# A change to a kernel

A Trainium2 kernel in raw Bass. Each change is traced through the code before it is run; then its result is given, and at the end why.

## The inputs

From the reference program:

~~~python
D_MODEL = 1024
BATCH = 1
SEQ = 256
DEPTH = 2
N_A_LAYERS = (DEPTH + 1) // 2
N_B_LAYERS = DEPTH // 2
N_DENSE = (DEPTH + 1) // 2
N_MOE = DEPTH // 2
MLA_HEADS = 8
QK_NOPE = 128
QK_ROPE = 64
V_HEAD = 128
Q_LORA = 384
KV_LORA = 256
ROPE_THETA = 10000.0
Q_BLOCK = 128
SWA_HEADS = 16
SWA_KV_HEADS = 2
SWA_HEAD_DIM = 64
WINDOW = 128
BLOCK = 128
REL_BUCKETS = 32
REL_MAX_DIST = 128
D_FF = 2816
N_EXPERTS = 8
TOP_K = 2
D_FF_EXPERT = 3584
EPS = 1e-6
NEG_INF = -1e30
kernel_name = "yoco_mla_swa_sink_t5_moe_trunk"
_drawn_inputs = setup_inputs
def setup_inputs(seed: int = 0) -> dict:
    key = jax.random.key(seed)
    ks = iter(jax.random.split(key, 40))
    f32 = jnp.float32
    def w(shape, fan_in):
        return jax.random.normal(next(ks), shape, f32) * (fan_in ** -0.5)
    def gain(shape):
        return 1.0 + 0.1 * jax.random.normal(next(ks), shape, f32)
    def small(shape, s=0.02):
        return s * jax.random.normal(next(ks), shape, f32)
    x = jax.random.normal(next(ks), (BATCH, SEQ, D_MODEL), f32)
    offset = jax.random.randint(next(ks), (BATCH, 1), 0, 1024, dtype=jnp.int32)
    positions = (offset + jnp.arange(SEQ, dtype=jnp.int32)[None, :]).astype(jnp.int32)
    kvw = SWA_KV_HEADS * SWA_HEAD_DIM
    return {
        "x": x,
        "positions": positions,
        "mla_w_in": w((N_A_LAYERS, D_MODEL, Q_LORA + KV_LORA + QK_ROPE), D_MODEL),
        "mla_g_q": gain((N_A_LAYERS, Q_LORA)),
        "mla_g_kv": gain((N_A_LAYERS, KV_LORA)),
        "mla_w_uq": w((N_A_LAYERS, Q_LORA, MLA_HEADS * (QK_NOPE + QK_ROPE)), Q_LORA),
        "mla_w_ukv": w((N_A_LAYERS, KV_LORA, MLA_HEADS * (QK_NOPE + V_HEAD)), KV_LORA),
        "mla_w_o": w((N_A_LAYERS, MLA_HEADS * V_HEAD, D_MODEL), MLA_HEADS * V_HEAD),
        "kv_g": gain((D_MODEL,)),
        "kv_w": w((D_MODEL, 2 * kvw), D_MODEL),
        "kv_b": small((2 * kvw,)),
        "swa_w_q": w((N_B_LAYERS, D_MODEL, SWA_HEADS * SWA_HEAD_DIM), D_MODEL),
        "swa_b_q": small((N_B_LAYERS, SWA_HEADS * SWA_HEAD_DIM)),
        "swa_sinks": small((N_B_LAYERS, SWA_HEADS), 0.5),
        "swa_w_o": w((N_B_LAYERS, SWA_HEADS * SWA_HEAD_DIM, D_MODEL), SWA_HEADS * SWA_HEAD_DIM),
        "swa_b_o": small((N_B_LAYERS, D_MODEL)),
        "rel_bias": small((REL_BUCKETS, SWA_HEADS), 0.5),
        "g_attn": gain((DEPTH, D_MODEL)),
        "g_ffn": gain((DEPTH, D_MODEL)),
        "ffn_w_gate": w((N_DENSE, D_MODEL, D_FF), D_MODEL),
        "ffn_w_up": w((N_DENSE, D_MODEL, D_FF), D_MODEL),
        "ffn_w_down": w((N_DENSE, D_FF, D_MODEL), D_FF),
        "moe_w_router": w((N_MOE, D_MODEL, N_EXPERTS), D_MODEL),
        "moe_w_gate": w((N_MOE, N_EXPERTS, D_MODEL, D_FF_EXPERT), D_MODEL),
        "moe_w_up": w((N_MOE, N_EXPERTS, D_MODEL, D_FF_EXPERT), D_MODEL),
        "moe_w_down": w((N_MOE, N_EXPERTS, D_FF_EXPERT, D_MODEL), D_FF_EXPERT),
        "g_final": gain((D_MODEL,)),
    }
def setup_inputs(seed=0):
    import zlib
    import numpy as np
    out = dict(_drawn_inputs(seed))
    spreads = {}
    factors = {'swa_b_q': 5.837, 'swa_sinks': 7.107}
    for name, (base, spread) in spreads.items():
        noise = np.random.default_rng([zlib.crc32(name.encode()), seed]).standard_normal(out[name].shape)
        drawn = base * np.exp(spread * noise) if base else spread * noise
        out[name] = __import__('jax').numpy.asarray(drawn.astype(out[name].dtype))
    for name, factor in factors.items():
        out[name] = (out[name] * factor).astype(out[name].dtype)
    return out
~~~

## The kernel

This version passes the check below. Parts that the changes do not touch are left out, as marked.

~~~python
from contextlib import ExitStack
import numpy as np
import concourse.bass as bass
from concourse import mybir
ALU = mybir.AluOpType
ACT = mybir.ActivationFunctionType
AX = mybir.AxisListType
F32 = mybir.dt.float32
F32R = mybir.dt.float32r
BF16 = mybir.dt.bfloat16
I32 = mybir.dt.int32
U32 = mybir.dt.uint32
P = 128
D = 1024
KD = D // P
S = 256
TT = S // P
# ... lines 18 to 23 left out
AH, KVH, HD = 16, 2, 64
G = AH // KVH
# ... lines 26 to 31 left out
NE, DFE = 8, 3584
# ... lines 33 to 36 left out
SLOTS = 96
NARROW = 64
REST = SLOTS - NARROW
SWEEPS = -(-S // SLOTS)
ITEMS_MAX = NE * SWEEPS
# ... lines 42 to 45 left out
LAPS = 16
FIRST_AT = 12
C_ID, C_TRI, C_ONE, C_MLA, C_WIN, C_IOTA = 0, 128, 256, 384, 768, 1024
C_E8 = C_IOTA + SLOTS
C_THR = C_E8 + NE
C_INV = C_THR + 1
# ... lines 52 to 58 stand in the diff
C2 = float(np.float32(np.round((TWO_PI - 6.28125) * 2 ** 20) / 2 ** 20))
C3 = float(np.float32(TWO_PI - 6.28125 - np.round((TWO_PI - 6.28125) * 2 ** 20) / 2 ** 20))
PI_LO = float(np.nextafter(np.float32(np.pi), np.float32(0)))
def constants():
    c = np.zeros((P, C_N), np.float32)
    r = np.arange(P)
# ... lines 65 to 72 left out
    c[:, C_IOTA:C_IOTA + SLOTS] = np.arange(SLOTS)
    c[:, C_E8:C_E8 + NE] = np.arange(NE)
# ... lines 75 to 81 left out
class Semaphores:
    def __init__(self, sem):
# ... lines 84 to 86 left out
        self.smalls_loaded = sem("smalls_loaded")
# ... lines 88 to 104 left out
        self.rstd_ready = sem("rstd_ready")
        self.xn_ready = sem("xn_ready")
        self.xT_mm = sem("xT_mm")
        self.xT_ready = sem("xT_ready")
# ... lines 109 to 166 left out
        self.esink_ready = sem("esink_ready")
        self.sp_ready = sem("sp_ready")
        self.spT_mm = sem("spT_mm")
        self.spT_ready = sem("spT_ready")
        self.spv_mm = sem("spv_mm")
# ... lines 172 to 177 stand in the diff
        self.gate_exp = sem("gate_exp")
        self.route_cum_mm = sem("route_cum_mm")
        self.counts_ready = sem("counts_ready")
        self.piece_landed = [sem("piece_landed%d" % n) for n in range(LAPS)]
        self.ahead_loaded = sem("ahead_loaded")
        self.gu_read = sem("gu_read")
        self.gu_mm = sem("gu_mm")
        self.sg_ready = sem("sg_ready")
        self.hh_ready = sem("hh_ready")
        self.tr_mm = sem("tr_mm")
        self.hhT_ready = sem("hhT_ready")
        self.down_mm = sem("down_mm")
        self.y_ready_a = sem("y_ready_a")
        self.y_ready_v = sem("y_ready_v")
# ... lines 192 to 197 stand in the diff
        self.sgt_mm = sem("sgt_mm")
        self.sgt_ready = sem("sgt_ready")
        self.scat_mm = sem("scat_mm")
        self.h_added = sem("h_added")
def build(nc, x, positions, w_in, g_q, g_kv, w_uq, w_ukv, w_o, kv_g, kv_w, kv_b, swa_w_q, swa_b_q,
          swa_sinks, swa_w_o, swa_b_o, rel_bias, g_attn, g_ffn, f_gate, f_up, f_down, w_router,
          e_gate, e_up, e_down, g_final, consts, out):
    with ExitStack() as ctx:
# ... lines 206 to 212 left out
        ps = ctx.enter_context(nc.psum_tensor("ps", [P, 8, 512], F32))
# ... lines 214 to 217 left out
        xn = sb("xn", [P, TT, D])
        xT = sb("xT", [P, KD, S])
        xT2 = sb("xT2", [P, KD, S])
        arena = sb("arena", [P, 12288])
        cst = sb("cst", [P, C_N])
        vecs = sb("vecs", [V_N, P])
        vecT = sb("vecT", [P, V_N])
        pos_i = sb("pos_i", [P, TT], I32)
        pos_f = sb("pos_f", [P, TT])
        stat = sb("stat", [P, 16])
        wr = sb("wr", [P, KD, NE])
# ... lines 229 to 233 left out
        slots = sb("slots", [P, TT, ITEMS_MAX + 1])
        gates = sb("gates", [P, TT, ITEMS_MAX + 1])
        rt = sb("rt", [P, TT, 72])
        ridx = sb("ridx", [P, TT, 8], U32)
        ident = cst[:, C_ID:C_ID + P]
# ... lines 239 to 287 left out
        SWO_BANK = (5, 3, 0, 1)
        T_BANK = ((6, 7, 6), (0, 1, 2))
        GATHER_BANK, DOWN_BANK = 4, 6
# ... lines 291 to 295 left out
        grow = carve(D)
# ... lines 297 to 302 left out
        sel = carve(TT * SLOTS, "p (t n) -> p t n", t=TT)
        selg = carve(TT * SLOTS, "p (t n) -> p t n", t=TT)
        sgt = carve(TT * P, "p (t n) -> p t n", t=TT)
        xgT = carve(KD * SLOTS, "p (k n) -> p k n", k=KD)
# ... lines 307 to 435 left out
        def _(sp):
            for t, landed in enumerate((s.x_loaded0, s.x_loaded1)):
                sp.dma_start(h[:, t, :], x[0, t * P:(t + 1) * P, :]).then_inc(landed, 16)
            loads = [
                (vecs[V_GA0:V_GA0 + 8, :], g_attn[0].rearrange("(k n) -> k n", n=P)),
                (vecs[V_GF0:V_GF0 + 8, :], g_ffn[0].rearrange("(k n) -> k n", n=P)),
                (vecs[V_GA1:V_GA1 + 8, :], g_attn[1].rearrange("(k n) -> k n", n=P)),
                (vecs[V_KVG:V_KVG + 8, :], kv_g.rearrange("(k n) -> k n", n=P)),
                (vecs[V_GQ:V_GQ + 3, :], g_q[0].rearrange("(k n) -> k n", n=P)),
                (vecs[V_GKV:V_GKV + 2, :], g_kv[0].rearrange("(k n) -> k n", n=P)),
# ... lines 446 to 451 stand in the diff
            for dst, src in loads:
                sp.dma_start(dst, src, allow_slow_non_contiguous=dst.dtype == I32).then_inc(s.smalls_loaded, 16)
            for n, (name, src, k, cols, _, _) in enumerate(stream):
                old = earlier_fill(n, slot_of[n])
                if old is not None:
                    sp.wait_ge(stream[old][4], stream[old][5])
                sp.dma_start(w_of(name), src).then_inc(slot_landed[slot_of[n]], 16)
# ... lines 459 to 463 left out
            def room_for(i, m, first):
                if m < LAPS:
                    if not first:
                        sp.wait_ge(s.down_mm, i * (2 * TILES) + (last_down_row(m + 2 * LAPS) + 2 - 2 * TILES))
# ... lines 468 to 477 left out
                if k < KD - 1:
                    sp.wait_ge(s.gu_read, i * (2 * KD - 2) + (half * (KD - 1) + k + 2))
                else:
                    sp.wait_ge(s.gu_mm, i * 8 + (4 * half + 5))
# ... lines 482 to 504 left out
        def _(pool):
            more = [
# ... lines 507 to 515 left out
            def rstd(dst, src, n=1):
                done[0] += 1
                pool.wait_ge(s.ms_ready, done[0])
                nc.gpsimd.tensor_tensor(stat[:, dst:dst + n], stat[:, src:src + n], cst[:, C_MH:C_MH + n], ALU.pow).then_inc(s.rstd_ready, 1)
# ... lines 520 to 524 left out
            for dst, src in more:
                pool.dma_start(dst, src).then_inc(s.biasrows_loaded, 16)
# ... lines 527 to 537 left out
            pool.dma_start(bo_row, swa_b_o[0:1, :].to_broadcast([P, D])).then_inc(s.rel_loaded, 16)
            pool.dma_start(grow, g_ffn[1:2, :].to_broadcast([P, D])).then_inc(s.rel_loaded, 16)
            pool.wait_ge(s.rel_loaded, 16 * 10)
            pool.wait_ge(s.xn_ready, 6)
            for t in range(TT):
                nc.gpsimd.tensor_tensor(h[:, t, :], h[:, t, :], bo_row, ALU.add).then_inc(s.bo_added, 1)
            rstd_rows()
            pool.wait_ge(s.swo_mm, 4)
            pool.dma_start(gfin, g_final.rearrange("(a n) -> a n", a=1).to_broadcast([P, D])).then_inc(s.rel_loaded, 16)
            pool.wait_ge(s.ahead_loaded, 32)
            pool.wait_ge(s.gu_read, 2)
# ... lines 549 to 552 left out
        def _(act):
            def squares(t):
                act.activation(xn[:, t, :], h[:, t, :], ACT.Square, accum_out=stat[:, t:t + 1]).then_inc(s.ssq_ready, 1)
# ... lines 556 to 560 left out
            act.copy(vecT[:], ps[:, 0, 0:V_N]).then_inc(s.vecT_ready, 1)
# ... lines 562 to 564 left out
            for t in range(TT):
                act.wait_ge(s.latq_mm, t + 1)
                act.activation(cq[:, t, :], ps[:, 4 + t, 0:QL], ACT.Square, accum_out=stat[:, t:t + 1]).then_inc(s.ssq_ready, 1)
            for t in range(TT):
                act.wait_ge(s.latkv_mm, t + 1)
                act.activation(ckv[:, t, :], ps[:, 6 + t, 0:KVL], ACT.Square, accum_out=stat[:, 6 + t:7 + t]).then_inc(s.ssq_ready, 1)
            for u in range(8):
                if u == 2:
# ... lines 573 to 576 left out
                    act.copy(krT, ps[:, 1, 0:S]).then_inc(s.krT_ready, 1)
                act.wait_ge(s.qk_mm, u + 1)
                dst = qT if u < 4 else kT
                act.copy(dst[:, 2 * (u % 4):2 * (u % 4) + 2, :], ps[:, QK_BANK[u], :].rearrange("p (k n) -> p k n", k=2)).then_inc(s.qk_ready, 1)
            for n in range(4):
                t, half = n // 2, n % 2
                act.wait_ge(s.ukv_v_mm, n + 1)
                act.copy(v_rows[:, t, half * 512:(half + 1) * 512], ps[:, n, :]).then_inc(s.v_ready, 1)
            for i in range(MH + 1):
# ... lines 586 to 592 left out
                if i >= 1:
# ... lines 594 to 596 left out
                    act.copy(pT[:, (i - 1) % 2, :], ps[:, 4 + (i - 1) % 2, 0:3 * P]).then_inc(s.pT_ready, 1)
            def w_hi_part(q):
# ... lines 599 to 602 left out
                act.copy(hi, w).then_inc(s.whi_ready, 1)
            w_hi_part(0)
            w_hi_part(1)
            for t in range(TT):
                act.wait_ge(s.h_attn0, 2 * t + 2)
                squares(t)
                for b in range(2):
                    act.wait_ge(s.xg_ready, 2 * t + b + 1)
                    act.copy(xT_hi[:, 4 * b:4 * b + 4, t * P:(t + 1) * P], x_gained(t, b)).then_inc(s.xhi_ready, 1)
            for q in range(2, NU + 2):
# ... lines 613 to 622 left out
                for c, t in rows_T_of(q - 2):
# ... lines 624 to 626 left out
                    act.copy(hidden_T_place(fhhT_hi, c, t), hidden_T_bank(c, t)).then_inc(s.fhhT_hi_ready, 1)
# ... lines 628 to 632 left out
            for t in range(TT):
                act.wait_ge(s.sv_mm, t + 1)
                act.copy(sv[:, t, :], ps[:, 7 if t == 0 else 5, 0:P]).then_inc(s.sv_ready, 1)
            def sq_evac(u):
                act.wait_ge(s.sq_mm, u + 1)
                for j in range(2):
                    g = 2 * u + j
                    act.activation(sqT[:, g, :], ps[:, Q_BANK[u], j * S:(j + 1) * S], ACT.Identity, bias=gcol(V_BQ, g)).then_inc(s.sq_ready, 1)
# ... lines 641 to 648 left out
            def spT_evac(i):
# ... lines 650 to 652 left out
                act.copy(spT[:, i % 2, :], ps[:, i % 2, 0:3 * P]).then_inc(s.spT_ready, 1)
            def swa_out(i):
# ... lines 655 to 657 left out
                act.copy(soT[part:part + 64, 4 * v + g // 2, :], ps[part:part + 64, 6 + i % 2, 0:S]).then_inc(s.soT_ready, 1)
# ... lines 659 to 680 left out
            for t in range(TT):
                act.wait_ge(s.h_attn1, 2 * t + 2)
                squares(t)
            act.wait_ge(s.gate_arg, 1)
            act.activation(rt[:, :, 49:50], rt[:, :, 48:49], ACT.Exp).then_inc(s.gate_exp, 1)
            def silu_part(i, n, narrow):
                c, a = n % 4, n % 2
                act.wait_ge(s.gu_mm, i * 8 + (n + 2))
                act.wait_ge(s.hh_ready, i * 8 + max(n - 1, 0) + 1)
                if narrow:
# ... lines 691 to 694 left out
                act.activation(sg[64:SLOTS, a, :], ps[SLOTS:P, c, 0:CH], ACT.Silu).then_inc(s.sg_ready, 1)
            def hhT_evac(i, half, n, narrow):
                act.wait_ge(s.tr_mm, i * 6 + (3 * half + n + 2))
                m = NARROW if narrow else SLOTS
                j0, j1 = GROUPS[n]
                src = ps[:, T_BANK[half][n], 0:(j1 - j0) * SLOTS].rearrange("p (j n) -> p j n", j=j1 - j0)
                act.copy(hhT[:, half, j0:j1, 0:m], src[:, :, 0:m]).then_inc(s.hhT_ready, 1)
            act.sem_inc(s.sg_ready, 1)
# ... lines 703 to 708 stand in the diff
            items = act.value_load(n_items[0:1, 0:1], min_val=NE, max_val=ITEMS_MAX)
            def act_item(i, narrow):
                act.wait_ge(s.sgt_mm, i + 2)
                act.copy(sgt[0:SLOTS].rearrange("p t n -> p (t n)"), ps[0:SLOTS, 7, 0:S]).then_inc(s.sgt_ready, 1)
                for half in range(2):
                    for c in range(4):
                        silu_part(i, 4 * half + c, narrow)
                    for n in range(3):
                        hhT_evac(i, half, n, narrow)
                act.wait_ge(s.gath_mm, i + 3)
                act.copy(xgT[:, 4:8, :].rearrange("p k n -> p (k n)"), ps[:, GATHER_BANK + 1, 0:4 * SLOTS]).then_inc(s.xgT_ready_a, 1)
                act.wait_ge(s.down_mm, i * (2 * TILES) + (2 * TILES + 1))
                if narrow:
                    act.copy(ysb[0:NARROW, 0:512], ps[0:NARROW, DOWN_BANK, :]).then_inc(s.y_ready_a, 1)
                    return
                act.copy(ysb[NARROW:SLOTS, 512:1024], ps[SLOTS:P, DOWN_BANK, :]).then_inc(s.act_chain, 1)
                act.copy(ysb[0:SLOTS, 0:512], ps[0:SLOTS, DOWN_BANK, :]).then_inc(s.y_ready_a, 1)
# ... lines 726 to 731 left out
            for t in range(TT):
                act.wait_ge(s.h_added, items * 4 + (2 * t + 3))
                act.activation(xT[:].rearrange("p k n -> p (k n)")[:, t * D:(t + 1) * D], h[:, t, :], ACT.Square,
                               accum_out=stat[:, t:t + 1]).then_inc(s.ssq_ready, 1)
            orow = out[0].rearrange("(t p) d -> t p d", p=P)
            for t in range(TT):
                act.wait_ge(s.xn_ready, 9 + t)
                act.dma_start(orow[t], xn[:, t, :]).then_inc(s.out_stored, 16)
        @block.tensor
        def _(pe):
            def rows_to_T(n, t, off):
                pe.wait_ge(s.xn_ready, 2 * n + t + 1)
                for k in range(KD):
# ... lines 745 to 751 stand in the diff
            rows_to_T(0, 1, 0)
            for name, bank, n, sem in (("win_q", 4, QL, s.latq_mm), ("win_kv", 6, KVL + ROPE, s.latkv_mm)):
                weights_here(pe, name)
                w = w_of(name)
                for t in range(TT):
                    pe.wait_ge(s.xT_ready, 2 * t + 2)
                    for k in range(KD):
                        mm = pe.matmul(ps[:, bank + t, 0:n], xT[:, k, t * P:(t + 1) * P], w[:, k, :],
# ... lines 760 to 762 left out
            for k in range(3):
                for t in range(TT):
                    mm = pe.transpose(ps[:, k // 2, (k % 2) * S + t * P:(k % 2) * S + (t + 1) * P],
                                      cq[:, t, k * P:(k + 1) * P], ident)
# ... lines 767 to 937 left out
            pe.wait_ge(s.xT_ready, 6)
            pe.wait_ge(s.whi_ready, 2)
            pe.wait_ge(s.wlo_ready, 2)
            for t in range(TT):
                if t == 1:
                    rows_to_T(1, 1, 4)
                    pe.wait_ge(s.xT_ready, 8)
# ... lines 945 to 959 left out
            for t in range(TT):
                if t == 1:
                    rows_to_T(2, 1, 0)
                pe.wait_ge(s.xT_ready, 10 + 4 * t)
# ... lines 964 to 969 left out
                pe.matmul(ps[:, b, 0:P], cst[0:1, C_ONE:C_ONE + P], kvb_row[0:1, :], start=False, stop=True).then_inc(s.sv_mm, 1)
            pe.wait_ge(s.xT_ready, 16)
# ... lines 972 to 998 left out
            def sprobs_T(i):
# ... lines 1000 to 1004 left out
                pe.transpose(ps[:, i % 2, 2 * P:3 * P], bias1[:, i, P:2 * P], ident).then_inc(s.spT_mm, 1)
# ... lines 1006 to 1024 left out
            def swo_product(n, tiles, first, last):
                t, half = n // 2, n % 2
                w = w_of("swo%d" % half)
                for k in tiles:
                    mm = pe.matmul(ps[:, SWO_BANK[n], :], soT[:, k, t * P:(t + 1) * P], w[:, k, :],
                                   start=(first and k == tiles[0]), stop=(last and k == tiles[-1]))
                if last:
                    mm.then_inc(s.swo_mm, 1)
# ... lines 1033 to 1048 left out
            swo_product(0, (0, 4, 1, 5), True, False)
            quad_out(2, False)
            spv(11)
            pe.wait_ge(s.ss_ready, 2 * AH)
            pe.wait_ge(s.soT_ready, 12)
            swo_product(0, (2, 6), False, False)
            swo_product(1, (0, 4, 1, 5, 2, 6), True, False)
            quad_out(3, False)
            spv(AH - 1)
# ... lines 1058 to 1086 stand in the diff
                for j in range(3):
                    pe.matmul(ps[32 * j:32 * j + 32, bank, :], thirds[j], left, start=first, stop=last)
                pe.matmul(ps[SLOTS:P, bank, :], thirds[2], right, start=first, stop=last)
                for j, cols in ((0, 0), (1, 0), (0, LASTQ), (1, LASTQ)):
                    q = 32 * j + cols // 4
                    mm = pe.matmul(ps[q:q + 32, bank + 1, 0:LASTQ], thirds[j], right[:, cols:cols + LASTQ], start=first, stop=last)
                return mm
            def wide_products(i, half, k, lhs, wg, wu):
# ... lines 1095 to 1101 left out
                def ups_of(c):
# ... lines 1103 to 1105 left out
                    if last:
                        mm.then_inc(s.gu_mm, 1)
                    return mm
                for c in (0, 2):
                    if first and half == 1:
                        pe.wait_ge(s.hh_ready, i * 8 + (c + 3))
# ... lines 1112 to 1115 left out
            def narrow_products(i, half, k, lhs, wg, wu):
                for c in range(4):
                    if k == 0 and half == 1:
                        pe.wait_ge(s.hh_ready, i * 8 + (c + 2))
                    cols = slice(c * CH, (c + 1) * CH)
                    pe.matmul(ps[0:NARROW, c, 0:CH], lhs, wu[:, cols], start=(k == 0), stop=(k == KD - 1))
                    mm = pe.matmul(ps[64:64 + NARROW, c, 0:CH], lhs, wg[:, cols], start=(k == 0), stop=(k == KD - 1))
                    if k == KD - 1:
                        mm.then_inc(s.gu_mm, 1)
                return mm
            def products(i, half, k, narrow):
                mg, mu = ppos[("g", half, k)], ppos[("u", half, k)]
# ... lines 1128 to 1135 stand in the diff
                    mm = wide_products(i, half, k, xgT[:, k, :], piece(mg), piece(mu))
                if k < KD - 1:
                    mm.then_inc(s.gu_read, 1)
            def scatter(i, t):
                if t == 0:
                    pe.wait_ge(s.y_ready_a, i + 1)
                    pe.wait_ge(s.y_ready_v, i + 1)
                    pe.wait_ge(s.sgt_ready, i + 1)
                for half in range(2):
                    j = 2 * t + half
                    if t == 1:
                        pe.wait_ge(s.h_added, i * 4 + (half + 2))
                    pe.matmul(ps[:, SCATTER_BANK[j], :], sgt[0:SLOTS, t, :], ysb[0:SLOTS, half * 512:(half + 1) * 512],
                              start=True, stop=True).then_inc(s.scat_mm, 1)
            def scatter_T(i):
                pe.wait_ge(s.selg_ready, i * 2 + 3)
                pe.wait_ge(s.h_added, i * 4 + 5)
                pe.transpose(ps[0:SLOTS, 7, 0:P], selg[:, 0, :], ident)
                pe.transpose(ps[0:SLOTS, 7, P:2 * P], selg[:, 1, :], ident).then_inc(s.sgt_mm, 1)
            def hidden_T(i, half, n, narrow):
                if n == 0:
                    pe.wait_ge(s.hh_ready, i * 8 + (4 * half + 5))
# ... lines 1158 to 1162 left out
                for j in range(j0, j1):
                    m = NARROW if narrow and j > j0 else SLOTS
                    c0 = (j - j0) * SLOTS
                    mm = pe.transpose(ps[:, T_BANK[half][n], c0:c0 + m], hh[0:m, :].rearrange("m (p j) -> m j p", j=TILES)[:, j, :], ident[0:m, 0:m])
                mm.then_inc(s.tr_mm, 1)
            def down(i, half, j, narrow):
# ... lines 1169 to 1177 left out
                first, last = r == 0, r == 2 * TILES - 1
                if narrow:
                    lhs = hhT[:, half, j, 0:NARROW]
                    pe.matmul(ps[0:NARROW, DOWN_BANK, :], lhs, w[:, 0:512], start=first, stop=last)
                    mm = pe.matmul(ps[64:64 + NARROW, DOWN_BANK + 1, :], lhs, w[:, 512:1024], start=first, stop=last)
# ... lines 1183 to 1189 stand in the diff
            pe.wait_ge(s.counts_ready, 1)
            items = pe.value_load(n_items[0:1, 0:1], min_val=NE, max_val=ITEMS_MAX)
            def pe_item(i, narrow):
                for k in range(KD):
                    products(i, 0, k, narrow)
# ... lines 1195 to 1200 left out
                for k in range(KD):
                    products(i, 1, k, narrow)
                    if k < 3:
                        hidden_T(i, 0, k, narrow)
                for j in range(TILES):
                    down(i, 0, j, narrow)
                    if j in (4, 9, 13):
                        hidden_T(i, 1, j // 5 if j < 13 else 2, narrow)
                pe.wait_ge(s.sel_ready, i * 2 + 5)
# ... lines 1210 to 1221 left out
        def _(dve):
            chain = [0]
            def link(ins):
                chain[0] += 1
                ins.then_inc(s.dve_chain, 1)
                dve.wait_ge(s.dve_chain, chain[0])
            squares, norms = [0], [0]
            def mean_squares(dst, src, width, n=1, tiles=1):
                squares[0] += tiles
                norms[0] += 1
                dve.wait_ge(s.ssq_ready, squares[0])
                dve.tensor_scalar(stat[:, dst:dst + n], stat[:, src:src + n], 1.0 / width, EPS, ALU.mult, ALU.add).then_inc(s.ms_ready, 1)
            def norm_rows(t, gain=None):
                mean_squares(2 + t, t, D)
                dve.wait_ge(s.rstd_ready, norms[0])
                if gain is None:
                    dve.tensor_scalar(xn[:, t, :], h[:, t, :], stat[:, 4 + t:5 + t], None, ALU.mult).then_inc(s.xn_ready, 1)
                else:
                    dve.scalar_tensor_tensor(out=xn[:, t, :], in0=h[:, t, :], scalar=stat[:, 4 + t:5 + t], in1=gain,
                                             op0=ALU.mult, op1=ALU.mult).then_inc(s.xn_ready, 1)
            def evac_xT(n, t, off, dst, gain):
                dve.wait_ge(s.xT_mm, 2 * n + t + 1)
                for b in range(2):
                    src = ps[:, off + 2 * t + b, :].rearrange("p (k n) -> p k n", k=4)
                    o = dst[:, 4 * b:4 * b + 4, t * P:(t + 1) * P]
                    if gain is None:
                        dve.tensor_copy(o, src).then_inc(s.xT_ready, 1)
                    else:
# ... lines 1250 to 1256 stand in the diff
            def reduced(dst, quarter):
                link(dve.tensor_scalar(ang[:, 1], ang[:, 0], float(1 / TWO_PI), quarter, ALU.mult, ALU.add))
                link(dve.tensor_scalar(ang[:, 1], ang[:, 1], MAGIC, MAGIC, ALU.add, ALU.subtract))
                link(dve.scalar_tensor_tensor(out=ang[:, 2], in0=ang[:, 1], scalar=-C1, in1=ang[:, 0], op0=ALU.mult, op1=ALU.add))
                link(dve.scalar_tensor_tensor(out=ang[:, 2], in0=ang[:, 1], scalar=-C2, in1=ang[:, 2], op0=ALU.mult, op1=ALU.add))
                link(dve.scalar_tensor_tensor(out=ang[:, 2], in0=ang[:, 1], scalar=-C3, in1=ang[:, 2], op0=ALU.mult, op1=ALU.add))
                link(dve.tensor_scalar(ang[:, 2], ang[:, 2], quarter * TWO_PI, PI_LO, ALU.add, ALU.min))
                dve.tensor_scalar(ang[:, dst], ang[:, 2], -PI_LO, None, ALU.max).then_inc(s.rope_arg, 1)
            norm_rows(0)
            norm_rows(1)
            dve.wait_ge(s.vecT_ready, 1)
            evac_xT(0, 0, 0, xT, V_GA0)
            evac_xT(0, 1, 0, xT, V_GA0)
# ... lines 1270 to 1272 left out
            mean_squares(8, 0, QL, 2, 2)
            dve.wait_ge(s.rstd_ready, 3)
            for t in range(TT):
                dve.tensor_scalar(cq[:, t, :], ps[:, 4 + t, 0:QL], stat[:, 12 + t:13 + t], None, ALU.mult).then_inc(s.cq_ready, 1)
            mean_squares(10, 6, KVL, 2, 2)
            dve.wait_ge(s.cT_mm, 1)
            for k in range(3):
                dve.tensor_scalar(cqT[:, k, :], ps[:, k // 2, (k % 2) * S:(k % 2 + 1) * S], gcol(V_GQ, k), None, ALU.mult).then_inc(s.cqT_ready, 1)
            dve.wait_ge(s.rstd_ready, 4)
            for t in range(TT):
                dve.tensor_scalar(ckv[:, t, :], ps[:, 6 + t, 0:KVL], stat[:, 14 + t:15 + t], None, ALU.mult).then_inc(s.ckv_ready, 1)
# ... lines 1284 to 1296 left out
            for t in range(TT):
# ... lines 1298 to 1307 left out
                dve.tensor_tensor(o[:, :, 0:HALF], a, b, ALU.subtract).then_inc(s.qrope_ready, 1)
# ... lines 1309 to 1311 left out
                dve.tensor_tensor(o[:, :, HALF:ROPE], a, b, ALU.add).then_inc(s.qrope_ready, 1)
# ... lines 1313 to 1316 left out
            def mla_max(i):
                dve.wait_ge(s.score_mm, i + 1)
                st = mstat[:, i, :]
                dve.tensor_tensor(probs[:, i, :], ps[:, i % 4, 0:3 * P], cst[:, C_MLA:C_MLA + 3 * P], ALU.add).then_inc(s.s_ready, 1)
# ... lines 1321 to 1323 left out
                dve.tensor_scalar(st[:, 2:4], st[:, 0:2], MLA_SCALE, None, ALU.mult).then_inc(s.negmax_ready, 2)
            def mla_norm(i):
# ... lines 1326 to 1328 left out
                dve.tensor_scalar(probs[:, i, 0:P], probs[:, i, 0:P], st[:, 6:7], None, ALU.mult).then_inc(s.p_ready, 1)
                dve.tensor_scalar(probs[:, i, P:3 * P], probs[:, i, P:3 * P], st[:, 7:8], None, ALU.mult).then_inc(s.p_ready, 1)
# ... lines 1331 to 1333 left out
            for i in range(MH + 3):
                if i < MH:
                    mla_max(i)
                if 1 <= i <= MH:
                    mla_norm(i - 1)
# ... lines 1339 to 1344 stand in the diff
            dve.wait_ge(s.rel_loaded, 16 * 8)
            by_h = [tabs_h[:, n, :].rearrange("p (k v g) -> p k v g", k=4, v=KVH) for n in range(2)]
            dve.tensor_tensor(tabs[:].rearrange("p (k g v) -> p k v g", k=4, v=KVH), by_h[0], by_h[1], ALU.subtract).then_inc(s.table_step, 1)
            for n in range(3):
                dve.wait_ge(s.table_step, 2 * n + 1)
                dve.tensor_copy(tab_parts[:, n, :], tabs[:]).then_inc(s.delta_ready, 1)
                if n < 2:
                    dve.wait_ge(s.delta_ready, n + 1)
                    dve.tensor_tensor(tabs[:], tabs[:], tab_parts[:, n, :], ALU.subtract).then_inc(s.table_step, 2)
            link(dve.tensor_copy(sinks[:].rearrange("p (g v) -> p v g", v=KVH), sinks_h[:].rearrange("p (v g) -> p v g", v=KVH)))
            def add_out(n, mm, done, bank=(0, 1, 2, 3)):
                t, half = n // 2, n % 2
                dve.wait_ge(mm, n + 1)
                hv = h[:, t, half * 512:(half + 1) * 512]
                dve.tensor_tensor(hv, hv, ps[:, bank[n], :], ALU.add).then_inc(done, 1)
            def w_lo_part(q):
# ... lines 1361 to 1365 left out
                dve.tensor_tensor(lo, w, hi.bitcast(F32), ALU.subtract).then_inc(s.wlo_ready, 1)
            def evac_xT_split(t):
                dve.wait_ge(s.xT_mm, 2 + t + 1)
                for b in range(2):
                    src = ps[:, 4 + 2 * t + b, :].rearrange("p (k n) -> p k n", k=4)
                    g = vecT[:, V_GF0 + 4 * b:V_GF0 + 4 * b + 4].unsqueeze(2).to_broadcast([P, 4, P])
                    dve.tensor_tensor(x_gained(t, b), src, g, ALU.mult).then_inc(s.xg_ready, 1)
                for b in range(2):
# ... lines 1374 to 1376 left out
                    dve.tensor_tensor(xT_lo[part], x_gained(t, b), xT_hi[part].bitcast(F32), ALU.subtract).then_inc(s.xT_ready, 1)
# ... lines 1378 to 1393 left out
            def bias_out(r):
                dve.wait_ge(s.bias_mm, r + 1)
                for dst, c0, nj, m, n in ((bias1, 0, 2, C_WIN, S), (bias0, 128, 1, C_WIN + P, P)):
                    src = ps[:, 7, c0:c0 + nj * 64].rearrange("p (j k h) -> p j k h", j=nj, k=4)
                    mask = cst[:, m:m + n].rearrange("p (k j) -> p j k", k=4)[:, nj * r:nj * r + nj, :]
                    o = dst.rearrange("p h (k j) -> p j k h", k=4)[:, nj * r:nj * r + nj]
                    dve.tensor_tensor(o, src, mask.unsqueeze(3).to_broadcast([P, nj, 4, AH]), ALU.add).then_inc(s.bias_ready, 1)
            def ffn_hidden(c, t):
# ... lines 1402 to 1405 left out
                dve.tensor_tensor(fhh[:, t, 0:n], fsg[:, t, 0:n], ps[:, 2 * t + 1, 0:n], ALU.mult).then_inc(s.fhh_ready, 1)
# ... lines 1407 to 1410 left out
            def hidden_T_lo(c, t):
                dve.wait_ge(s.fhhT_hi_ready, both_or(c, t))
                dve.tensor_tensor(hidden_T_place(fhhT_lo, c, t), hidden_T_bank(c, t),
                                  hidden_T_place(fhhT_hi, c, t).bitcast(F32), ALU.subtract).then_inc(s.fhhT_lo_ready, 1)
            def ffn_add(n):
# ... lines 1416 to 1421 left out
                dve.tensor_tensor(hv, hv, ps[:, 5 + n % 2, :], ALU.add).then_inc(s.fh_added, 1)
# ... lines 1423 to 1451 left out
            def swa_scores(q):
                for i in range(4 * q, 4 * q + 4):
                    dve.wait_ge(s.sscore_mm, i + 1)
                    b = 2 + i % 3
                    dve.scalar_tensor_tensor(out=bias0[:, i, :], in0=ps[:, b, 0:P], scalar=SWA_SCALE, in1=bias0[:, i, :],
                                             op0=ALU.mult, op1=ALU.add).then_inc(s.ss_ready, 1)
                    dve.scalar_tensor_tensor(out=bias1[:, i, :], in0=ps[:, b, P:3 * P], scalar=SWA_SCALE, in1=bias1[:, i, :],
                                             op0=ALU.mult, op1=ALU.add).then_inc(s.ss_ready, 1)
# ... lines 1460 to 1466 left out
                dve.tensor_scalar(sstat[:, 1, :, c], sstat[:, 5, :, c], -1.0, None, ALU.mult).then_inc(s.snegmax_ready, 1)
            def swa_norm(q):
# ... lines 1469 to 1471 left out
                link(dve.tensor_tensor(sstat[:, 6, :, c], sstat[:, 4, :, c], sstat[:, 3, :, c], ALU.add))
                link(dve.reciprocal(sstat[:, 7, :, c], sstat[:, 6, :, c]))
                for i in range(4 * q, 4 * q + 4):
                    dve.tensor_scalar(bias0[:, i, :], bias0[:, i, :], sstat[:, 7, 0, i:i + 1], None, ALU.mult).then_inc(s.sp_ready, 1)
                    dve.tensor_scalar(bias1[:, i, :], bias1[:, i, :], sstat[:, 7, 1, i:i + 1], None, ALU.mult).then_inc(s.sp_ready, 1)
            swa_scores(0)
            swa_norm(0)
            swa_scores(1)
            swa_norm(1)
            swa_scores(2)
            swa_scores(3)
            swa_norm(2)
# ... lines 1484 to 1502 stand in the diff
            dve.wait_ge(s.router_mm, 2)
            link(dve.tensor_copy(lg, ps[:, 2, 0:TT * NE].rearrange("p (t n) -> p t n", t=TT)))
            dve.max(top[:, 0, :], lg[:, 0, :])
            link(dve.max(top[:, 1, :], lg[:, 1, :]))
            dve.max_index(ridx[:, 0, :], top[:, 0, :], lg[:, 0, :])
            link(dve.max_index(ridx[:, 1, :], top[:, 1, :], lg[:, 1, :]))
            link(dve.tensor_copy(idx, ridx[:]))
# ... lines 1510 to 1528 stand in the diff
            link(dve.tensor_reduce(rt[:, 0, 28:29], more, AX.X, ALU.add))
            link(dve.tensor_scalar(n_items[:, 0:1], rt[:, 0, 28:29], float(NE), None, ALU.add))
            for w in range(SWEEPS):
                wide_w = dve.tensor_scalar(wide[:, w * NE:(w + 1) * NE], counts, w * SLOTS + NARROW + 0.5, None, ALU.is_ge)
                if w < SWEEPS - 1:
# ... lines 1534 to 1541 stand in the diff
            link(dve.tensor_tensor(z[:, :, 4:5], z[:, :, 1:2], z[:, :, 3:4], ALU.mult))
            link(dve.tensor_tensor(g1, o1, z[:, :, 3:4].to_broadcast([P, TT, NE]), ALU.mult))
            link(dve.tensor_tensor(o2, o2, z[:, :, 4:5].to_broadcast([P, TT, NE]), ALU.mult))
            for w in range(SWEEPS):
                link(dve.tensor_tensor(gates[:, :, w * NE:(w + 1) * NE], g1, o2, ALU.add))
            iota = cst[:, C_IOTA:C_IOTA + SLOTS]
            items = dve.value_load(n_items[0:1, 0:1], min_val=NE, max_val=ITEMS_MAX)
            def add_rows(i, j):
                t, half = j // 2, j % 2
                dve.wait_ge(s.scat_mm, i * 4 + (j + 2))
                hv = h[:, t, half * 512:(half + 1) * 512]
                dve.tensor_tensor(hv, hv, ps[:, SCATTER_BANK[j], :], ALU.add).then_inc(s.h_added, 1)
            def dve_item(i, narrow):
                for j in range(4):
                    add_rows(i, j)
                dve.wait_ge(s.sgt_mm, i + 1)
                for t in range(TT):
                    dve.tensor_scalar(selg[:, t, :], iota, slots[:, t, bass.ds(i, 1)], gates[:, t, bass.ds(i, 1)], ALU.is_equal, ALU.mult).then_inc(s.selg_ready, 1)
                dve.wait_ge(s.gath_mm, i + 2)
                for t in range(TT):
                    dve.tensor_scalar(sel[:, t, :], iota, slots[:, t, bass.ds(i + 1, 1)], None, ALU.is_equal).then_inc(s.sel_ready, 1)
                for n in range(8):
                    half, c, a = n // 4, n % 4, n % 2
                    m = NARROW if narrow else SLOTS
# ... lines 1566 to 1572 stand in the diff
                    dve.tensor_copy(ysb[0:NARROW, 512:1024], ps[64:64 + NARROW, DOWN_BANK + 1, :]).then_inc(s.y_ready_v, 1)
                else:
                    dve.tensor_copy(ysb[0:NARROW, 512:768], ps[0:NARROW, DOWN_BANK + 1, 0:LASTQ]).then_inc(s.y_last, 1)
                    dve.tensor_copy(ysb[0:NARROW, 768:1024], ps[64:64 + NARROW, DOWN_BANK + 1, 0:LASTQ]).then_inc(s.y_ready_v, 1)
            with dve.Fori(0, items) as i:
# ... lines 1578 to 1585 left out
            for t in range(TT):
                norm_rows(t, gfin)
_INS = ["x", "positions", "mla_w_in", "mla_g_q", "mla_g_kv", "mla_w_uq", "mla_w_ukv", "mla_w_o", "kv_g", "kv_w", "kv_b",
        "swa_w_q", "swa_b_q", "swa_sinks", "swa_w_o", "swa_b_o", "rel_bias", "g_attn", "g_ffn", "ffn_w_gate", "ffn_w_up",
# ... lines 1590 to 1605 left out
~~~

## The check

Each version is built for the chip and then run in the instruction-level simulator with its race detector on. The run must end, and the outputs must be finite and agree with the reference within bounds. A version can fail by a data race, a semaphore race, a deadlock, NaN or inf, wrong values, a read of memory that it has not written, or a refusal by the build. The simulator fills memory that was never written with NaN and refuses most reads of bytes that still belong to an earlier tile.

## Change 1, to the kernel above

~~~diff
--- before.py
+++ after.py
@@ -52,7 +52,8 @@
 C_MH = C_INV + HALF
 C_N = C_MH + TT
 V_GA0, V_GF0, V_GA1, V_KVG, V_GQ, V_GKV, V_KVB, V_BQ = 0, 8, 16, 24, 32, 35, 37, 38
-V_N = V_BQ + G
+V_GF1 = V_BQ + G
+V_N = V_GF1 + KD
 MAGIC = 1.5 * 2.0 ** 23
 TWO_PI = 2 * np.pi
 C1 = float(np.float32(6.28125))
@@ -172,6 +173,8 @@
         self.soT_ready = sem("soT_ready")
         self.swo_mm = sem("swo_mm")
         self.h_attn1 = sem("h_attn1")
+        self.hT_mm = sem("hT_mm")
+        self.hT_ready = sem("hT_ready")
         self.router_mm = sem("router_mm")
         self.route_mask = sem("route_mask")
         self.gate_arg = sem("gate_arg")
@@ -192,6 +195,7 @@
         self.y_last = sem("y_last")
         self.sel_ready = sem("sel_ready")
         self.gath_mm = sem("gath_mm")
+        self.gath_first = sem("gath_first")
         self.xgT_ready_a = sem("xgT_ready_a")
         self.xgT_ready_v = sem("xgT_ready_v")
         self.selg_ready = sem("selg_ready")
@@ -446,6 +450,7 @@
                 (vecs[V_KVB:V_KVB + 1, :], kv_b[0:P].rearrange("(k n) -> k n", n=P)),
                 (vecs[V_BQ:V_BQ + G, 0:HD], swa_b_q[0, 0:512].rearrange("(k n) -> k n", n=HD)),
                 (vecs[V_BQ:V_BQ + G, HD:P], swa_b_q[0, 512:1024].rearrange("(k n) -> k n", n=HD)),
+                (vecs[V_GF1:V_GF1 + 8, :], g_ffn[1].rearrange("(k n) -> k n", n=P)),
                 (pos_i[:], positions[0].rearrange("(t p) -> p t", p=P)),
             ]
             sp.dma_start(cst[:], consts).then_inc(s.consts_loaded, 16)
@@ -703,6 +708,8 @@
             act.sem_inc(s.hhT_ready, 1)
             act.sem_inc(s.y_ready_a, 1)
             act.sem_inc(s.sgt_ready, 1)
+            act.wait_ge(s.gath_first, 2)
+            act.copy(xgT[:, 0:4, :].rearrange("p k n -> p (k n)"), ps[:, GATHER_BANK, 0:4 * SLOTS]).then_inc(s.xgT_ready_v, 1)
             act.wait_ge(s.gath_mm, 2)
             act.copy(xgT[:, 4:8, :].rearrange("p k n -> p (k n)"), ps[:, GATHER_BANK + 1, 0:4 * SLOTS]).then_inc(s.xgT_ready_a, 2)
             act.wait_ge(s.counts_ready, 1)
@@ -745,7 +752,7 @@
                     mm = pe.transpose(ps[:, off + 2 * t + k // 4, (k % 4) * P:(k % 4 + 1) * P], xn[:, t, k * P:(k + 1) * P], ident)
                 mm.then_inc(s.xT_mm, 1)
             pe.wait_ge(s.consts_loaded, 16)
-            pe.wait_ge(s.smalls_loaded, 160)
+            pe.wait_ge(s.smalls_loaded, 176)
             pe.transpose(ps[:, 0, 0:V_N], vecs[:], ident[0:V_N, 0:V_N]).then_inc(s.vecT_mm, 1)
             pe.wait_ge(s.vecT_ready, 1)
             rows_to_T(0, 0, 0)
@@ -1058,29 +1065,44 @@
             pe.wait_ge(s.soT_ready, AH)
             swo_product(0, (3, 7), False, True)
             swo_product(1, (3, 7), False, True)
+            def h_to_T(t, half):
+                pe.wait_ge(s.h_attn1, 2 * t + half + 1)
+                for j in range(4):
+                    k = 4 * half + j
+                    mm = pe.transpose(ps[:, 4 + 2 * t + half, j * P:(j + 1) * P], h[:, t, k * P:(k + 1) * P], ident)
+                mm.then_inc(s.hT_mm, 1)
+            def router(t, half):
+                pe.wait_ge(s.hT_ready, 2 * t + half + 1)
+                for k in range(4 * half, 4 * half + 4):
+                    mm = pe.matmul(ps[:, 2, t * NE:(t + 1) * NE], xT[:, k, t * P:(t + 1) * P], wr[:, k, :], start=(k == 0), stop=(k == KD - 1))
+                if half == 1:
+                    mm.then_inc(s.router_mm, 1)
             swo_product(2, range(KD), True, True)
-            rows_to_T(3, 0, 4)
-            swo_product(3, range(KD), True, True)
-            for t in range(TT):
-                if t == 1:
-                    rows_to_T(3, 1, 4)
-                pe.wait_ge(s.xT_ready, 18 + 2 * t)
-                for k in range(KD):
-                    mm = pe.matmul(ps[:, 2, t * NE:(t + 1) * NE], xT[:, k, t * P:(t + 1) * P], wr[:, k, :], start=(k == 0), stop=(k == KD - 1))
-                mm.then_inc(s.router_mm, 1)
+            h_to_T(0, 0)
+            h_to_T(0, 1)
+            swo_product(3, range(4), True, False)
+            h_to_T(1, 0)
+            swo_product(3, range(4, KD), False, True)
+            router(0, 0)
+            router(0, 1)
+            router(1, 0)
+            h_to_T(1, 1)
+            router(1, 1)
             pe.wait_ge(s.route_mask, 1)
             tri, ones = cst[:, C_TRI:C_TRI + P], cst[:, C_ONE:C_ONE + P]
             m0, m1 = rt[:, 0, 8:16], rt[:, 1, 8:16]
             pe.matmul(ps[:, 1, 0:8], tri, m0, start=True, stop=True)
             pe.matmul(ps[:, 1, 8:16], ones, m0, start=True, stop=False)
-            pe.matmul(ps[:, 1, 8:16], tri, m1, start=False, stop=True)
-            pe.matmul(ps[:, 1, 16:24], ones, m0, start=True, stop=False)
-            pe.matmul(ps[:, 1, 16:24], ones, m1, start=False, stop=True).then_inc(s.route_cum_mm, 1)
+            pe.matmul(ps[:, 1, 8:16], tri, m1, start=False, stop=True).then_inc(s.route_cum_mm, 1)
+            pe.matmul(ps[:, 3, 0:8], ones, m0, start=True, stop=False)
+            pe.matmul(ps[:, 3, 0:8], ones, m1, start=False, stop=True).then_inc(s.route_cum_mm, 1)
             def gather():
                 for k in range(KD):
                     for t in range(TT):
                         mm = pe.matmul(ps[:, GATHER_BANK + k // 4, (k % 4) * SLOTS:(k % 4 + 1) * SLOTS], xn[:, t, k * P:(k + 1) * P], sel[:, t, :],
                                        start=(t == 0), stop=(t == TT - 1))
+                    if k == 3:
+                        mm.then_inc(s.gath_first, 1)
                 mm.then_inc(s.gath_mm, 1)
             def wide_step(bank, slots, left, right, first, last):
                 thirds = [slots[:, 32 * j:32 * j + 32] for j in range(3)]
@@ -1128,8 +1150,9 @@
                 piece_here(pe, i, mg)
                 piece_here(pe, i, mu)
                 if half == 0 and k == 0:
+                    pe.wait_ge(s.xgT_ready_v, i + 2)
+                if half == 0 and k == 4:
                     pe.wait_ge(s.xgT_ready_a, i + 2)
-                    pe.wait_ge(s.xgT_ready_v, i + 2)
                 if narrow:
                     mm = narrow_products(i, half, k, xgT[:, k, 0:NARROW], piece(mg), piece(mu))
                 else:
@@ -1183,7 +1206,7 @@
                 else:
                     mm = wide_step(DOWN_BANK, hhT[:, half, j, :], w[:, 0:512], w[:, 512:1024], first, last)
                 mm.then_inc(s.down_mm, 1)
-            for q in (s.gu_mm, s.gu_read, s.tr_mm, s.down_mm, s.gath_mm, s.sgt_mm, s.scat_mm):
+            for q in (s.gu_mm, s.gu_read, s.tr_mm, s.down_mm, s.gath_mm, s.gath_first, s.sgt_mm, s.scat_mm):
                 pe.sem_inc(q, 1)
             pe.wait_ge(s.sel_ready, 3)
             gather()
@@ -1250,7 +1273,7 @@
                         g = vecT[:, gain + 4 * b:gain + 4 * b + 4].unsqueeze(2).to_broadcast([P, 4, P])
                         dve.tensor_tensor(o, src, g, ALU.mult).then_inc(s.xT_ready, 1)
             dve.wait_ge(s.consts_loaded, 16)
-            dve.wait_ge(s.smalls_loaded, 160)
+            dve.wait_ge(s.smalls_loaded, 176)
             link(dve.tensor_copy(pos_f[:], pos_i[:]))
             for t in range(TT):
                 link(dve.tensor_scalar(ang[:, 0, t, :], cst[:, C_INV:C_INV + HALF], pos_f[:, t:t + 1], None, ALU.mult))
@@ -1339,6 +1362,7 @@
                 if i >= 3:
                     mla_out(i - 3)
             dve.wait_ge(s.biasrows_loaded, 16 * 12)
+            link(dve.tensor_tensor(wr[:], wr[:], vecT[:, V_GF1:V_GF1 + KD].unsqueeze(2).to_broadcast([P, KD, NE]), ALU.mult))
             link(dve.tensor_copy(posq[:], posq_i[:]))
             link(dve.tensor_copy(posk[:], posk_i[:]))
             link(dve.tensor_scalar(posk[:], posk[:], cst[:, C_THR:C_THR + 1], None, ALU.add))
@@ -1484,19 +1508,27 @@
             swa_norm(3)
             dve.wait_ge(s.bo_added, 2)
             dve.wait_ge(s.rel_loaded, 16 * 10)
+            def evac_hT(t, half):
+                dve.wait_ge(s.hT_mm, 2 * t + half + 1)
+                src = ps[:, 4 + 2 * t + half, :].rearrange("p (k n) -> p k n", k=4)
+                dve.tensor_copy(xT[:, 4 * half:4 * half + 4, t * P:(t + 1) * P], src).then_inc(s.hT_ready, 1)
             add_out(0, s.swo_mm, s.h_attn1, SWO_BANK)
             add_out(1, s.swo_mm, s.h_attn1, SWO_BANK)
             norm_rows(0, grow)
             add_out(2, s.swo_mm, s.h_attn1, SWO_BANK)
-            evac_xT(3, 0, 4, xT, None)
-            add_out(3, s.swo_mm, s.h_attn1, SWO_BANK)
-            norm_rows(1, grow)
+            evac_hT(0, 0)
+            evac_hT(0, 1)
+            evac_hT(1, 0)
             dve.memset(ysb[:], 0.0).then_inc(s.y_last, 1)
             dve.memset(sgt[:], 0.0).then_inc(s.y_last, 1)
             dve.memset(hh[:], 0.0).then_inc(s.y_last, 1)
             dve.memset(slots[:, :, ITEMS_MAX:ITEMS_MAX + 1], -1.0).then_inc(s.y_last, 1)
             dve.memset(gates[:, :, ITEMS_MAX:ITEMS_MAX + 1], 0.0).then_inc(s.y_last, 1)
-            evac_xT(3, 1, 4, xT, None)
+            for q in (s.sel_ready, s.selg_ready, s.hh_ready, s.y_ready_v, s.xgT_ready_v, s.h_added):
+                dve.sem_inc(q, 1)
+            add_out(3, s.swo_mm, s.h_attn1, SWO_BANK)
+            evac_hT(1, 1)
+            mean_squares(3, 1, D)
             lg, mask, top, idx = (rt[:, :, 8 * n:8 * n + 8] for n in range(4))
             o1, o2, z, g1 = (rt[:, :, 8 * n:8 * n + 8] for n in range(4, 8))
             e8 = cst[:, C_E8:C_E8 + NE].unsqueeze(1).to_broadcast([P, TT, NE])
@@ -1510,19 +1542,21 @@
             dve.tensor_tensor(o1, e8, idx[:, :, 0:1].to_broadcast([P, TT, NE]), ALU.is_equal)
             link(dve.tensor_tensor(o2, e8, idx[:, :, 1:2].to_broadcast([P, TT, NE]), ALU.is_equal))
             dve.tensor_tensor(mask, o1, o2, ALU.add).then_inc(s.route_mask, 1)
-            dve.tensor_tensor(z[:, :, 0:1], top[:, :, 1:2], top[:, :, 0:1], ALU.subtract).then_inc(s.gate_arg, 1)
+            link(dve.tensor_tensor(z[:, :, 0:1], top[:, :, 1:2], top[:, :, 0:1], ALU.subtract))
+            dve.wait_ge(s.rstd_ready, norms[0])
+            dve.scalar_tensor_tensor(out=xn[:, 1, :], in0=h[:, 1, :], scalar=stat[:, 5:6], in1=grow,
+                                     op0=ALU.mult, op1=ALU.mult).then_inc(s.xn_ready, 1)
+            dve.tensor_tensor(z[:, :, 0:1], z[:, :, 0:1], stat[:, 4:6].unsqueeze(2), ALU.mult).then_inc(s.gate_arg, 1)
             dve.wait_ge(s.route_cum_mm, 1)
             cum = rt[:, :, 64:72]
             link(dve.scalar_tensor_tensor(out=cum, in0=ps[:, 1, 0:TT * NE].rearrange("p (t n) -> p t n", t=TT), scalar=1.0, in1=mask,
                                           op0=ALU.add, op1=ALU.mult))
+            for t in range(TT):
+                dve.tensor_scalar(sel[:, t, :], cst[:, C_IOTA:C_IOTA + SLOTS], 1.0, cum[:, t, 0:1], ALU.add, ALU.is_equal).then_inc(s.sel_ready, 1)
             for w in range(SWEEPS):
                 link(dve.tensor_scalar(slots[:, :, w * NE:(w + 1) * NE], cum, -1.0 - w * SLOTS, None, ALU.add))
-                if w == 0:
-                    for q in (s.sel_ready, s.selg_ready, s.hh_ready, s.y_ready_v, s.xgT_ready_v, s.h_added):
-                        dve.sem_inc(q, 1)
-                    for t in range(TT):
-                        dve.tensor_scalar(sel[:, t, :], cst[:, C_IOTA:C_IOTA + SLOTS], slots[:, t, 0:1], None, ALU.is_equal).then_inc(s.sel_ready, 1)
-            counts, top_count, more = ps[:, 1, 16:24], rt[:, 0, 24:25], rt[:, 0, 25:25 + SWEEPS - 1]
+            dve.wait_ge(s.route_cum_mm, 2)
+            counts, top_count, more = ps[:, 3, 0:8], rt[:, 0, 24:25], rt[:, 0, 25:25 + SWEEPS - 1]
             link(dve.tensor_reduce(top_count, counts, AX.X, ALU.max))
             for w in range(1, SWEEPS):
                 link(dve.tensor_scalar(more[:, w - 1:w], top_count, w * SLOTS + 0.5, float(NE), ALU.is_ge, ALU.mult))
@@ -1534,8 +1568,6 @@
                     link(wide_w)
             wide_w.then_inc(s.counts_ready, 1)
             dve.wait_ge(s.counts_ready, 1)
-            dve.wait_ge(s.gath_mm, 2)
-            dve.tensor_copy(xgT[:, 0:4, :].rearrange("p k n -> p (k n)"), ps[:, GATHER_BANK, 0:4 * SLOTS]).then_inc(s.xgT_ready_v, 1)
             dve.wait_ge(s.gate_exp, 1)
             link(dve.tensor_scalar(z[:, :, 2:3], z[:, :, 1:2], 1.0, None, ALU.add))
             link(dve.reciprocal(z[:, :, 3:4], z[:, :, 2:3]))
@@ -1566,7 +1598,7 @@
                     dve.wait_ge(s.sg_ready, i * 16 + (2 * n + 3))
                     dve.wait_ge(s.tr_mm, i * 6 + (3 * half + 1))
                     dve.tensor_tensor(hh[0:m, c * CH:(c + 1) * CH], sg[0:m, a, :], ps[0:m, c, 0:CH], ALU.mult).then_inc(s.hh_ready, 1)
-                dve.wait_ge(s.gath_mm, i + 3)
+                dve.wait_ge(s.gath_first, i + 3)
                 dve.tensor_copy(xgT[:, 0:4, :].rearrange("p k n -> p (k n)"), ps[:, GATHER_BANK, 0:4 * SLOTS]).then_inc(s.xgT_ready_v, 1)
                 dve.wait_ge(s.down_mm, i * (2 * TILES) + (2 * TILES + 1))
                 if narrow:
~~~

### Trace

1. The diff, in order.
- `V_GF1 = V_BQ + G` = 46 and `V_N` = 54. `vecs` and `vecT` gain eight rows and columns.
- New semaphores: `hT_mm`, `hT_ready`, `gath_first`.
- SP: one more small load, `g_ffn[1]` into `vecs[46:54]`.
- ACT: the first copy of `xgT[:, 0:4]` from bank 4, incrementing `xgT_ready_v`.
- PE and DVE: `smalls_loaded` 160 becomes 176.
- PE: `h_to_T` transposes raw `h` into banks 4 to 7; `router` is split into halves in bank 2; the counts move from bank 1 to bank 3; `gather` increments `gath_first`; the `xgT_ready_a` wait moves to k == 4.
- DVE: `wr` is multiplied by the gain; `evac_hT` is added; memsets and token `sem_inc`s move ahead of `add_out(3)`; the normalisation of `xn[:, 1]` moves after routing; the gate argument is scaled by rstd; `sel` comes from `cum`; counts wait for `route_cum_mm` 2; the first `xgT` copy is removed; the loop copy waits for `gath_first`.

2. Small loads. Printed: six, then KVB, two BQ loads and `pos_i`, making 10, or 160. One more gives 176, as both waits have it. The transpose writes `ps[:, 0, 0:54]` with `ident[0:54, 0:54]`, and ACT copies `0:V_N`. All 54 rows have a load. This closes.

3. Mathematics of the router. Old: logits from h·rstd·g against `wr`. New: h against g·`wr`. Each row differs only by the positive factor rstd, so the top two are the same apart from fp32 rounding. The gate needs (l1−l0)·rstd: `z[:, :, 0:1]` is multiplied by `stat[:, 4:6].unsqueeze(2)`, of shape [P,2,1], and columns 4 and 5 are the rstd of t = 0 and 1. `Exp` reads column 48 of `rt`, which is z column 0. This holds.

4. Is `wr` present when DVE scales it? The new line follows `dve.wait_ge(s.biasrows_loaded, 16 * 12)` and is linked. The load of `wr` is left out; nothing printed contradicts it. `vecT` is complete, since DVE waited for `vecT_ready`. PE sees the product through `hT_ready`, incremented later on DVE.

5. Deadlock in the new interleaving? PE: swo 2 (`swo_mm` 3), `h_to_T(0,0)` needs `h_attn1` 1, `(0,1)` needs 2, half of swo 3, `h_to_T(1,0)` needs 3, the rest of swo 3 (`swo_mm` 4), routers need `hT_ready` 1, 2, 3, `h_to_T(1,1)` needs `h_attn1` 4. DVE: adds 0 and 1, norm 0, add 2 (`swo_mm` 3), evacs at `hT_mm` 1, 2, 3, add 3 (`swo_mm` 4), evac at `hT_mm` 4. Each wait is fed by an earlier step of the other engine. No cycle.

6. Banks. `h_to_T` writes 4, 5, 6, 7. Bank 5 is `SWO_BANK[0]`; `h_to_T(0,1)` waits for `h_attn1` 2, after `add_out(0)` read it. Bank 4 held scores; PE waited for `ss_ready` 2*AH. Banks 6 and 7 held outputs; PE waited for `soT_ready` AH. Add 2 reads bank 0 while swo 3 writes bank 1; add 3 reads bank 1 while the router writes bank 2 and `h_to_T(1,1)` must wait for it. Closed.

7. Accumulation flags. `swo_product(3, range(4), True, False)` starts at k = 0; the second call has start False and stop at 7, and transposes between go to other banks. The router finishes t = 0 before t = 1 starts in bank 2, so the second start clears bits nobody needs. Both partial calls keep k == 0 and k == 7 right. In bank 1 the first group ends before the second starts; the counts in bank 3 are alone there. DVE reads bank 1 at `route_cum_mm` 1 while PE writes bank 3, so no collision arises. Bank 3's old reader was `add_out(1)`, done.

8. `xT` reuse. `evac_hT(0,0)` waits for `hT_mm` 1; PE matmuls complete in program order (the Trainium skill's TensorE page), so older reads of `xT` are over. `router(1, 0)` reads columns of t = 1, k 0 to 3, with `hT_ready` 3; the write of k 4 to 7 is disjoint.

9. rstd for row 1. `mean_squares(3, 1, D)` takes the place of the start of `norm_rows(1)`; `squares[0]` and `norms[0]` advance the same number of times. ACT's `squares(1)` waits for `h_attn1` 4, given by add 3 before this point. The `xn` write waits for `rstd_ready`, so it follows ACT's scratch write to `xn[:, 1]`. Pool still makes the same pair.

10. PE lost its `xn_ready` wait of 8. Can `gather` read `xn[:, 1]` early? PE waits for `sel_ready` 3: one token plus two `sel` writes, and these follow the `xn` write on DVE after a linked `cum`. The VectorE queue is strict FIFO, and the second `sel` increment comes on an engine completion. The read is ordered.

11. `sel` from `cum`: (iota + 1) == cum. An unselected row has cum 0 and never matches; a selected row matches iota = cum − 1, as before. The scalars are an immediate and a [P,1] fp32 pointer, a form the engine's page allows for each.

12. Tokens moved early, directly after memsets. A bare `sem_inc` need not follow the memsets' completion. Could PE's scatter of item 0 read `ysb` unset, since `y_ready_v` 1 is the token? PE passed `sel_ready` 3 before its item loop, and that follows the memsets on DVE. ACT's `hh_ready` token matters only after `gu_mm` 2. This closes for the printed users.

13. `xgT_ready_v` has two incrementing engines. PE waits for 2 at i = 0: the DVE token and the ACT copy. DVE's loop increment waits for `gath_first` 3, which PE gives in item 0's gather, after its wait for 2. The token precedes `sel_ready` 3, the gather and hence ACT's increment. So the three are totally ordered and no wait can be met by a wrong one.

14. `gath_first`: PE token 1, first gather 2, item i gives i + 3. ACT waits for 2 and reads bank 4 while PE writes bank 5: different banks. DVE overwrites `xgT[:, 0:4]` after the gather's first half, which follows all products. Good.

15. The `xgT_ready_a` wait at k == 4 also guards ACT's read of bank 5. Does PE write bank 5 earlier in the item? Products use 0 to 3. `SCATTER_BANK` is left out, but `scatter_T` waits for all of `h_added` before writing bank 7 and scatter waits for both `y_ready`s, which fits 6 and 7. `xgT[:, 4:8]` is read only from k = 4.

16. The memsets of `ysb`, `sgt`, `hh` now run after `hT_mm` 3 but before `swo_mm` 4, while PE may still read `soT` tiles 4 to 7 and `swo1`. `sgt` is a carve of a shared arena; where `ysb`, `hh`, `soT` lie is left out. The Pool wait for `swo_mm` 4 before the `gfin` load suggests that `gfin` may share bytes with those operands. The printed lines show no overlap with the memset tiles; this stays open.

17. Weighing: counts, tokens, banks and orders close. The riskiest access is `gather` reading `xn[:, 1]`, closed by `pe.wait_ge(s.sel_ready, 3)`. The residual is the early memsets against `soT`, which would be a data race. The forecast is a pass.

Verdict before the run: it passes the check (chance of passing: 70 in 100).

### Result

The version failed with a data race.

~~~text
PsumBankConflict: PSUM bank conflict (core 0): PE WRITE(ps) and the earlier Activation READ(ps) both use PSUM bank 5, partitions 0-31, and nothing orders them: the earlier instruction is Activation instruction #213 and engine PE is only synchronized with Activation instructions through #212.
Prior Instruction I-1724 : ACT TensorCopy wait:S[gath_mm]>=R[Activation_tmp_1721] out=[dt.float32@arena_set+1024:[[12288, 128], [1, 384]]] in=[dt.float32@ps_set+2560:[[4096, 128], [1, 384]]]  update:S[xgT_ready_a]++1
Current Instruction I-4399 :  PE Matmult out=[dt.float32@ps_set+2560:[[4096, 32], [1, 448]]] in=[dt.float32@ring_set+22400:[[28672, 128], [1, 448]], dt.float32@arena_set+640:[[12288, 128], [1, 32]]] start_tensor_calc=True stop_tensor_calc=False tile_size=(128, 32) tile_position=(0, 0) 
~~~

## Trying a fix

The prior instruction, I-1724, is ACT's copy into `xgT[:, 4:8]` after `gath_mm`; offset 2560 = 5 * 512, so it reads bank 5. The current one, I-4399, is a PE matmul of 448 columns into the same bank. Its 32-column operand at arena 640 is the start of `xgT`, since `xgT[:, 4:8]` starts at 1024 = 640 + 4 * 96; so k is 0. `narrow_products` uses banks 0 to 3, so the writer is likely in the left-out lines of `wide_products`. Step 15 gave all products banks 0 to 3. Moving the `xgT_ready_a` wait to k == 4 removed the order. A wide item needs it before k == 0, ahead of every bank 5 write; a narrow item can keep k == 4. Bank 4's reader is covered by the `xgT_ready_v` wait.

~~~diff
--- before.py
+++ after.py
@@ -1152,5 +1152,5 @@
                 if half == 0 and k == 0:
                     pe.wait_ge(s.xgT_ready_v, i + 2)
-                if half == 0 and k == 4:
+                if half == 0 and k == (0 if not narrow else 4):
                     pe.wait_ge(s.xgT_ready_a, i + 2)
                 if narrow:
~~~

At i = 0 the wait for `xgT_ready_a` 2 now precedes the first wide write of bank 5, and ACT gives both counts after its copy. Later items wait for i + 2, fed in the item before, so no cycle arises. Narrow products touch banks 0 to 3 before their k == 4 wait. No count changes. The remaining risk is a fault hidden behind this one, in the early memsets or the left-out lines; a pass is likelier. Chance of passing: 85 in 100.

The patched version passed the check.

The pass confirms that the early wait orders ACT's copy before the wide writes of bank 5; the patched version was not run on a chip. It cures the fault and gives up, for wide items only, the later wait, so the products for k = 0 to 3 cannot overlap that copy. That the wide writer stands in left-out lines was a reading the message supports. The message's copy, with `++1`, is the one in `act_item`, so the race is with a wide product of a later item; the forecast's sentence on later items covers it, and its item 0 concerns the prologue copy, which adds 2.

## Why change 1 failed

One wait had protected two things: the data of `xgT[:, 4:8]`, first used at k = 4, and the bank that ACT was still emptying. Before change 1 it stood at k == 0, ahead of the first wide write. By the Trainium skill's PSUM page, a TensorE write and a ScalarE read in one bank and quadrant collide with an error and wrong data when they overlap. A chip is exposed; not run.

The trace in hindsight. Step 15 went wrong: "Products use 0 to 3." `narrow_products` shows that, and it was assumed for wide items, whose body is mostly left out. The printed readers refute it. For 96 slots DVE reads `ps[0:m, c, 0:CH]`, rows 0 to 95, and `silu_part` reads gate slots 64 to 95 from `ps[SLOTS:P, c, 0:CH]`, rows 96 to 127. Every partition of banks 0 to 3 is then taken at 448 of 512 columns, and gate slots 0 to 63 of four chunks need further banks. `hidden_T(i, 0, k, narrow)` uses `T_BANK[0]`, banks 6 and 7, between the products of half 1, which points to 4 and 5, the gather's banks.

Step 14's bank argument covers the gather but not these products. Step 17 therefore ranked the wrong access as riskiest. Step 16's open point about the early memsets is no fault the check finds: the patched version has the same memsets.

To carry over. When a wait on a copy out of PSUM is moved later, check both the first read of the copied data and the first write to the bank it empties, separately for each path such as narrow and wide. Where a path's writes are not printed, derive its banks from the partitions and columns its readers use.
